# A change to a kernel

A Trainium2 kernel in raw Bass. Each change is traced through the code before it is run; then its result is given, and at the end why.

## The inputs

From the reference program:

~~~python
D_MODEL = 1024
BATCH = 1
SEQ = 2048
DEPTH = 2
EPS = 1e-6
GLA_HEADS = 4
GLA_DK = 64
GLA_DV = 128
GLA_GATE_RANK = 16
GLA_TAU = 16.0
GLA_CHUNK = 64
GLA_WIDTH = GLA_HEADS * GLA_DV
MLA_HEADS = 4
MLA_Q_RANK = 256
MLA_KV_RANK = 128
MLA_NOPE = 128
MLA_ROPE = 64
MLA_V = 128
MLA_QBLOCK = 128
MLA_WIDTH = MLA_HEADS * MLA_V
ROPE_THETA = 10000.0
SG_GROUPS = 8
SG_WIDTH = 2 * D_MODEL
SG_CHUNK = 128
N_EVEN = (DEPTH + 1) // 2
N_ODD = DEPTH // 2
EVEN_SPLITS = (GLA_HEADS * GLA_DK, GLA_HEADS * GLA_DK, GLA_WIDTH, GLA_GATE_RANK, GLA_GATE_RANK, GLA_WIDTH,
               MLA_Q_RANK, MLA_KV_RANK, MLA_ROPE, MLA_WIDTH)
EVEN_IN = sum(EVEN_SPLITS)
ODD_IN = 3 * SG_WIDTH
kernel_name = "hybrid_gla_mla_gmlp_encoder"
_drawn_inputs = setup_inputs
def setup_inputs(seed: int = 0) -> dict:
    key = jax.random.key(seed)
    ks = jax.random.split(key, 32)
    nrm = lambda k, shape, s: jax.random.normal(k, shape, jnp.float32) * s
    gain = lambda k, shape: 1.0 + nrm(k, shape, 0.02)
    D = D_MODEL
    x = nrm(ks[0], (BATCH, SEQ, D), 1.0)
    c = nrm(ks[1], (BATCH, D), 1.0)
    positions = jnp.arange(SEQ, dtype=jnp.int32)[None, :] + jax.random.randint(ks[2], (BATCH, 1), 0, 1024, jnp.int32)
    return {
        "x": x,
        "c": c,
        "positions": positions,
        "w_mod": nrm(ks[3], (DEPTH, D, 3 * D), 0.5 * D ** -0.5),
        "b_mod": nrm(ks[4], (DEPTH, 3 * D), 0.1),
        "g_pre": gain(ks[5], (DEPTH, D)),
        "g_post": gain(ks[6], (DEPTH, D)),
        "w_in_e": nrm(ks[7], (N_EVEN, D, EVEN_IN), D ** -0.5),
        "gla_w_gate_f": nrm(ks[8], (N_EVEN, GLA_GATE_RANK, GLA_HEADS * GLA_DK), GLA_GATE_RANK ** -0.5),
        "gla_b_gate_f": nrm(ks[9], (N_EVEN, GLA_HEADS * GLA_DK), 0.5),
        "gla_w_gate_b": nrm(ks[10], (N_EVEN, GLA_GATE_RANK, GLA_HEADS * GLA_DK), GLA_GATE_RANK ** -0.5),
        "gla_b_gate_b": nrm(ks[11], (N_EVEN, GLA_HEADS * GLA_DK), 0.5),
        "gla_g_norm": gain(ks[12], (N_EVEN, GLA_DV)),
        "mla_g_q": gain(ks[13], (N_EVEN, MLA_Q_RANK)),
        "mla_w_uq": nrm(ks[14], (N_EVEN, MLA_Q_RANK, MLA_HEADS * (MLA_NOPE + MLA_ROPE)), MLA_Q_RANK ** -0.5),
        "mla_g_kv": gain(ks[15], (N_EVEN, MLA_KV_RANK)),
        "mla_w_ukv": nrm(ks[16], (N_EVEN, MLA_KV_RANK, MLA_HEADS * (MLA_NOPE + MLA_V)), MLA_KV_RANK ** -0.5),
        "w_out_e": nrm(ks[17], (N_EVEN, GLA_WIDTH + MLA_WIDTH, D), (GLA_WIDTH + MLA_WIDTH) ** -0.5),
        "w_in_o": nrm(ks[18], (N_ODD, D, ODD_IN), D ** -0.5),
        "sg_g_norm": gain(ks[19], (N_ODD, SG_WIDTH)),
        "sg_b_norm": nrm(ks[20], (N_ODD, SG_WIDTH), 0.02),
        "sg_w_s": nrm(ks[21], (N_ODD, SG_GROUPS, SG_CHUNK, SG_CHUNK), SG_CHUNK ** -0.5),
        "sg_b_s": 1.0 + nrm(ks[22], (N_ODD, SG_GROUPS, SG_CHUNK), 0.1),
        "w_out_o": nrm(ks[23], (N_ODD, SG_WIDTH, D), SG_WIDTH ** -0.5),
    }
def setup_inputs(seed=0):
    import zlib
    import numpy as np
    out = dict(_drawn_inputs(seed))
    spreads = {}
    factors = {'g_pre': 3.381,
     'g_post': 6.079,
     'gla_g_norm': 8.0,
     'mla_g_q': 8.0,
     'mla_g_kv': 8.0,
     'sg_g_norm': 8.0,
     'sg_b_norm': 8.0,
     'sg_b_s': 2.708}
    for name, (base, spread) in spreads.items():
        noise = np.random.default_rng([zlib.crc32(name.encode()), seed]).standard_normal(out[name].shape)
        drawn = base * np.exp(spread * noise) if base else spread * noise
        out[name] = __import__('jax').numpy.asarray(drawn.astype(out[name].dtype))
    for name, factor in factors.items():
        out[name] = (out[name] * factor).astype(out[name].dtype)
    return out
~~~

## The kernel

This version passes the check below. Parts that the changes do not touch are left out, as marked.

~~~python
from contextlib import ExitStack
import numpy as np
import concourse.bass as bass
from concourse import mybir
F32 = mybir.dt.float32
F32R = mybir.dt.float32r
I32 = mybir.dt.int32
ALU = mybir.AluOpType
ACT = mybir.ActivationFunctionType
AX = mybir.AxisListType.X
ds = bass.ds
P = 128
D = 1024
S = 2048
KD = D // P
NT = S // P
NB = S // 512
EPS = 1e-6
TAU = 16.0
GH, DK, DV, RANK = 4, 64, 128, 16
MH, NOPE, ROPE, MV = 4, 128, 64, 128
QR, KVR = 256, 128
# ... lines 23 to 33 left out
N_TILES = 20
# ... lines 35 to 39 left out
def emit(nc, a, out):
# ... lines 41 to 51 left out
    with ExitStack() as ctx:
        def sem(name):
            return ctx.enter_context(nc.semaphore(name))
        def at(name, off, shape, dt=F32):
            return nc.alloc_sbuf_tensor_at(name, shape, dt, offset=off)
        K = 1024
# ... lines 58 to 67 left out
        zero = at("zero", base + 1632 + 8 * K, [P, 8])
# ... lines 69 to 90 left out
        PS = ctx.enter_context(nc.psum_tensor("PS", [P, 8, 512], F32))
# ... lines 92 to 256 left out
        s_pb = sem("s_pb")
# ... lines 258 to 278 left out
        NBLK = 4 * N_TILES
# ... lines 280 to 386 left out
        NG = 8
# ... lines 388 to 478 left out
        s_mm = sem("s_mm")
        s_ma = sem("s_ma")
        s_mb = sem("s_mb")
        s_las = [sem("s_las0"), sem("s_las1")]
        NU = 2 * NT
# ... lines 484 to 501 left out
        def level_store(sp, y):
            t, p = y // 2, y % 2
            sp.wait_ge(s_ma, 5 * y + 5)
            sp.wait_ge(s_mb, y + 1)
            sp.dma_start(gla_a[t, :, 2 * p:2 * p + 2, :], l_att[:, p, :, :]).then_inc(s_las[p], 16)
# ... lines 507 to 572 left out
        def level_across(act, y):
            t, p = y // 2, y % 2
            act.wait_ge(s_mm, y + 1)
            if t:
                act.wait_ge(s_las[p], 16 * t)
            for b in range(2):
                mine = slice(HB * b, HB * b + HB)
                op = act.activation(l_att[mine, p, :, HB * (1 - b):HB * (2 - b)], PS[mine, 2 + 2 * p:4 + 2 * p, NLV * HB:4 * P],
                                    ACT.Copy)
            op.then_inc(s_mb, 1)
# ... lines 583 to 588 left out
        s_bl = [sem("s_bl0"), sem("s_bl1")]
# ... lines 590 to 673 left out
        def proj_sp(sp):
# ... lines 675 to 688 left out
            for y in range(NU):
# ... lines 690 to 694 left out
                if y == NU - 3:
                    sp.wait_ge(s_wlo, N_TILES)
                    lat_consts(sp)
                    pos_load(sp, 0)
                if y == NU - 1:
                    sp.wait_ge(s_pb, 8 + NBLK - 2)
                    for t in range(2):
# ... lines 702 to 707 stand in the diff
                if n == -1:
# ... lines 709 to 713 left out
                if n >= 0:
# ... lines 715 to 724 stand in the diff
                    level_kq(sp, (y + 3) // 2, (y + 3) % 2)
                if n == -1:
                    back_decay(sp, 1)
        def proj_act(act):
# ... lines 729 to 732 left out
            for y in range(NU):
# ... lines 734 to 736 left out
                if n >= 0:
                    if n + 1 < NT:
# ... lines 739 to 750 stand in the diff
            for i in range(NG):
                gates_dve(dve, i)
            for y in range(NU):
# ... lines 754 to 790 left out
        M0 = H0
# ... lines 792 to 807 left out
        ckh = at("ckh", M0 + 79 * K, [P, S], F32R)
        ckl = at("ckl", M0 + 87 * K, [P, S], F32R)
        ck32 = at("ck32", M0 + 87 * K, [P, S])
        krh = at("krh", M0 + 95 * K, [P, S], F32R)
        krs = at("krs", M0 + 95 * K, [P, S])
        krl = at("krl", M0 + 103 * K, [P, S], F32R)
        kr32 = at("kr32", M0 + 103 * K, [P, S])
        wqh = at("wqh", M0 + 111 * K, [P, 2, D], F32R)
        wql = at("wql", M0 + 119 * K, [P, 2, D], F32R)
# ... lines 817 to 823 stand in the diff
        cosb = at("cosb", M0 + 171 * K, [P, 2, 512])
# ... lines 825 to 829 left out
        pos0 = at("pos0", M0 + 145 * K, [P, 512], I32)
# ... lines 831 to 839 stand in the diff
        s_pos, E_pos = s_gc, 80
# ... lines 841 to 845 left out
        s_pw = sem("s_pw")
        s_pkv, E_pkv = s_gmin, 4 * NG
        s_pwh = sem("s_pwh")
        s_pwl, E_pwl = s_ga, 6 * NG
# ... lines 850 to 877 left out
        s_mgz = sem("s_mgz")
# ... lines 879 to 884 stand in the diff
        Q_ORD = {n: o for o, n in enumerate(Q_COL)}
# ... lines 886 to 892 stand in the diff
            return 4 + n % 2
        def lat_load(sp, tb):
            if tb >= 2:
                sp.wait_ge(s_pl[tb % 2], 32)
            sp.dma_start(cq32[:, :, blk(tb)], projT[T_CQ:T_CQ + 2, :, blk(tb)].rearrange("n p c -> p n c")).then_inc(s_pl[tb % 2], 16)
            sp.dma_start(ck32[:, blk(tb)], projT[T_CKV, :, blk(tb)]).then_inc(s_pl[tb % 2], 16)
        def pos_load(sp, tb):
            if tb:
                sp.wait_ge(s_ang, N_ANG * (tb - 1) + 1)
            sp.dma_start((posi if tb else pos0)[:, :], a["pos"][:, blk(tb)].broadcast_to([P, 512])).then_inc(s_pos, 16)
        def lat_consts(sp):
# ... lines 904 to 909 stand in the diff
                    src = O_RKR + ROPE // 2 * ((half + r) % 2)
                    sp.dma_start(dst[half * 32:half * 32 + 32, :], projT[T_GA, src:src + 32, :]).then_inc(s_krl, 16)
        def nope_store(sp, tb, n):
            m = 4 * tb + n
            sp.wait_ge(s_qa, m + 1)
            sp.dma_start(q_all[0, :, n * S + tb * 512:n * S + (tb + 1) * 512], nst[:, n % 2, :]).then_inc(s_qn[n % 2], 16)
# ... lines 916 to 922 left out
        def lat_sp(sp, t):
# ... lines 924 to 928 left out
                nope_store(sp, (t - 2) // 4, (t - 2) % 4)
# ... lines 930 to 945 stand in the diff
            if ph == 0 and 1 <= tb:
                act.wait_ge(s_krd, E_krd + 4 * (tb - 1) + 3)
                act.activation(krh[:, blk(tb - 1)], kr32[:, blk(tb - 1)], ACT.Copy).then_inc(s_ph, 1)
            if t == 0:
                lat_weights_act(act)
            if ph == 0 and tb < NB:
# ... lines 952 to 954 left out
                act.activation(sqq[:, :, :], cq32[:, :, blk(tb)], ACT.Square).then_inc(s_psq, 1)
                act.activation(sqk[:, :], ck32[:, blk(tb)], ACT.Square).then_inc(s_psq, 1)
                act.activation(cqh[:, :, blk(tb)], cq32[:, :, blk(tb)], ACT.Copy).then_inc(s_ph, 1)
            if tb < NB and ph == (1 if tb else 2):
# ... lines 959 to 963 left out
                act.activation(sinb[:, tb % 2, :], ang, ACT.Sin, scale=mcol[:, 1:2]).then_inc(s_sin, 1)
                act.activation(absb[:, :], ang, ACT.Abs).then_inc(s_sin, 1)
                act.wait_ge(s_sin, E_sin + 3 * tb + 2)
                act.activation(cosb[:, tb % 2, :], absb[:, :], ACT.Sin, bias=mcol[:, 2:3], scale=-1.0).then_inc(s_sin, 1)
            if ph == 3 and tb < NB:
                act.wait_ge(s_pn, tb + 1)
# ... lines 970 to 976 stand in the diff
                tb, n = m // 4, NOPE_USE[m % 4]
# ... lines 978 to 980 left out
                act.activation(nst[:, m % 2, :], PS[:, l_bank(n), :], ACT.Copy).then_inc(s_qa, 1)
        def lat_dve(dve, t):
# ... lines 983 to 985 left out
            if ph == 0 and 1 <= tb:
                b = blk(tb - 1)
                dve.wait_ge(s_ph, 3 * tb)
                dve.tensor_tensor(krl[:, b], kr32[:, b], krh[:, b].bitcast(F32), ALU.subtract).then_inc(s_krd, 1)
            if ph == 0 and tb < NB:
# ... lines 991 to 993 left out
                dve.tensor_tensor(cql[:, :, b], cq32[:, :, b], cqh[:, :, b].bitcast(F32), ALU.subtract).then_inc(s_plo, 1)
            if ph == 1 and tb < NB:
# ... lines 996 to 999 left out
                dve.tensor_scalar(rq2[:, 1, r], PS[:, l_bank(0), 4:8], 1.0 / KVR, EPS, ALU.mult, ALU.add).then_inc(s_pr, 1)
# ... lines 1001 to 1004 left out
            if ph == 3 and tb < NB:
# ... lines 1006 to 1012 left out
                dve.tensor_tensor(kr32[:, b], kr32[:, b], krs[:, b], ALU.add).then_inc(s_krd, 1)
# ... lines 1014 to 1021 stand in the diff
# ... lines 1022 to 1066 left out
        def lat_pool(pool, t):
            if t >= 2:
                tb, part = (t + 2) // 4, (t + 2) % 4
# ... lines 1070 to 1077 left out
        def lat_pe(pe, t, part):
# ... lines 1079 to 1081 left out
            for n in LAT_USES[ph][part]:
                bank = PS[:, l_bank(n), :]
# ... lines 1084 to 1093 left out
                if n == 0:
                    pe.wait_ge(s_psq, 2 * tb + 2)
                    for u in range(4):
                        tok = slice(u * P, (u + 1) * P)
# ... lines 1098 to 1101 left out
                elif n == 2:
                    pe.wait_ge(s_pk, tb + 1)
                    for u in range(4):
                        mm = pe.matmul(bank[:, u * P:(u + 1) * P], rq2[:, 1, 4 * tb + u:4 * tb + u + 1].broadcast_to([P, P]),
                                       ident[:, :], start=True, stop=True)
                    mm.then_inc(s_prb, 1)
# ... lines 1108 to 1114 stand in the diff
                        pe.matmul(bank, wqh[:, k, c], cqh[:, k, blk(tb)], start=(k == 0), stop=False)
                        pe.matmul(bank, wqh[:, k, c], cql[:, k, blk(tb)], start=False, stop=False)
                        mm = pe.matmul(bank, wql[:, k, c], cqh[:, k, blk(tb)], start=False, stop=(k == 1))
# ... lines 1118 to 1122 left out
        def main_fk(sp, t):
            s, tok = t % 4, slice(t * P, (t + 1) * P)
# ... lines 1125 to 1128 left out
        def main_att(sp, t):
            for u in range(2):
                sp.wait_ge(s_las[u], 16 * (t + 1))
            sp.dma_start(attT[t % 4][:, :, :], gla_a[t, :, :, :]).then_inc(s_mla[t % 4], 16)
        def main_vs(sp, t):
            sp.wait_ge(s_bvs, 16 * (NT - t))
            sp.wait_ge(s_bss[(NT - 1 - t) % 2], 16 * ((NT - 1 - t) // 2 + 1))
            sp.dma_start(m_vs[t % 4][:, :], gla_vs[t, :, :]).then_inc(s_mla[t % 4], 16)
        def main_factors(act, t):
# ... lines 1138 to 1143 left out
            for h in range(2):
                act.activation(m_x[p][:, 1, h, :], m_fe[s][:, 1, h, :], ACT.Exp, bias=gtots[:, 2 + h, t:t + 1],
                               scale=-1.0 / TAU).then_inc(s_msx, 1)
                act.activation(m_x[p][:, 2, h, :], m_fe[s][:, 0, h, :], ACT.Exp, bias=gtots[:, h, t:t + 1],
                               scale=-1.0 / TAU).then_inc(s_msx, 1)
        def main_sp(sp):
# ... lines 1150 to 1161 left out
            def store(t):
# ... lines 1163 to 1171 stand in the diff
                stored(sp, j)
            load_z(0)
# ... lines 1174 to 1187 stand in the diff
                if t >= 2:
# ... lines 1189 to 1192 left out
        def main_act(act):
            def turned(t):
# ... lines 1195 to 1197 left out
                act.activation(m_kT[t % 2][:, :], PS[:, 6, 0:2 * P], ACT.Copy).then_inc(s_mkT, 1)
# ... lines 1199 to 1292 left out
        def main_pe(pe):
# ... lines 1294 to 1328 left out
            def sums(t):
# ... lines 1330 to 1332 left out
                elif t == 0:
                    pe.wait_ge(s_mm, NU)
                    pe.wait_ge(s_mb, NU)
# ... lines 1336 to 1346 left out
            for t in range(NT + 1):
# ... lines 1348 to 1350 left out
                if t:
# ... lines 1352 to 1364 stand in the diff
        qraw = at("qraw", M0 + 163 * K, [P, 2, 2, P])
        qsl = at("qsl", M0 + 165 * K, [P, 2, 3, P], F32R)
# ... lines 1367 to 1375 left out
        macc1 = at("macc1", M0 + 172 * K, [P, 3 * D])
        mw1 = at("mw1", M0 + 184 * K, [P, 2, 512])
        maccg = at("maccg", M0 + 159 * K, [P, D])
# ... lines 1379 to 1406 stand in the diff
        s_nm = sem("s_nm")
# ... lines 1408 to 1417 left out
        s_rz = sem("s_rz")
        s_ast = sem("s_ast")
# ... lines 1420 to 1430 stand in the diff
                pool.wait_ge(s_qr[u], 64 * NB)
# ... lines 1432 to 1434 left out
        def mod1_rows(sp):
            sp.wait_ge(s_mz, 3)
            sp.dma_start(macc1[0:1, :], a["bmod"][1:2, :]).then_inc(s_gp, 16)
            sp.dma_start(maccg[0:1, :], a["bmod"][0:1, 2 * D:]).then_inc(s_gp, 16)
# ... lines 1439 to 1442 left out
        def mod1_sum(dve, h, i, u):
            acc = maccg[:, u * 512:(u + 1) * 512] if h == MH - 1 else macc1[:, (2 * h + u) * 512:(2 * h + u + 1) * 512]
            dve.wait_ge(s_mw[u], i * 16 + 16 * (h * NP_ + KD // 2 + 1))
# ... lines 1446 to 1456 left out
        def mod1_end(dve):
            mod_end(dve, 1)
            for bank, m, j in ((1, 1, 0), (2, 1, 1), (3, 0, 0), (4, 0, 1)):
                g = gate[:, m, j * 512:(j + 1) * 512]
# ... lines 1461 to 1474 stand in the diff
                pe.wait_ge(s_exp, N * 4 + c + 5)
                pe.wait_ge(s_lo, N * 4 + c + 1)
                for j in range(4):
# ... lines 1478 to 1493 stand in the diff
                for k in range(4 * c, 4 * c + 4):
                    o, tok = PS[:, 6, 0:2 * P], slice(k * P, (k + 1) * P)
                    pe.matmul(o, vh[:, tok], pth[:, k, :], start=(k == 0), stop=False)
# ... lines 1497 to 1559 stand in the diff
            def exps(N, i, u, b):
# ... lines 1561 to 1563 left out
                act.activation(pb_[:, u, blk(b)], PS[:, b, :], ACT.Exp, bias=nm[:, u:u + 1],
                               scale=rq2[:, 0, ds(i * 2 + u, 1)], accum_out=rs4[:, u, b:b + 1]).then_inc(s_exp, 1)
            def his(N, J, u, c):
                act.wait_ge(s_T, N * 4 + c + 9)
# ... lines 1568 to 1611 stand in the diff
        def attn_dve(dve):
# ... lines 1613 to 1627 left out
            def los(N, u, c):
                dve.wait_ge(s_hi, N * 4 + c + 1)
                o = slice(4 * c, 4 * c + 4), slice(u * P, (u + 1) * P)
                dve.tensor_tensor(ptl[:, o[0], o[1]], PS[:, 4 + c % 2, :].rearrange("p (k q) -> p k q", k=4),
                                  pth[:, o[0], o[1]].bitcast(F32), ALU.subtract).then_inc(s_lo, 1)
            def shared(I):
                dve.wait_ge(s_rb, I + 2)
                dve.wait_ge(s_mlg, I * 16 + 16)
                dve.tensor_tensor(mzt[:, :], PS[:, 7, 0:2 * P], mzt[:, :], ALU.mult).then_inc(s_rz, 1)
            def outs(I):
                dve.wait_ge(s_rz, I + 2)
# ... lines 1639 to 1682 stand in the diff
            shared(MH * NP_ - 1)
            outs(MH * NP_ - 1)
            mod1_end(dve)
        def attn_pool(pool):
            def split(N, I, u):
                pool.wait_ge(s_qi[u], I * 16 + 16)
                pool.wait_ge(s_S, N * 4 + 4)
                pool.tensor_tensor(qsl[:, u, 0:3:2, :], qraw[:, u, :, :],
                                   zero[:, 0:1].unsqueeze(1).broadcast_to([P, 2, P]), ALU.add).then_inc(s_q, 1)
                pool.wait_ge(s_q, N * 3 + 7)
                pool.tensor_tensor(qsl[:, u, 1, :], qraw[:, u, 0, :], qsl[:, u, 0, :].bitcast(F32), ALU.subtract).then_inc(s_q, 1)
# ... lines 1694 to 1710 left out
        def attn_sp(sp):
# ... lines 1712 to 1725 left out
            def step(h, i, last):
                I = i + h * NP_
                for u in range(2):
                    if not last:
                        query(I * 2 + 2 + u, u)
                    mod1_load(sp, h, i, u)
                if not isinstance(i, int) or i:
                    store(h, i - 1, I - 1)
                elif h:
                    store(h - 1, NP_ - 1, I - 1)
                gates(h, i, I)
# ... lines 1737 to 1781 left out
        def tile_loop(eng, step, last=NT):
            with eng.Fori(O_G // 2 + 1, last // 2) as i:
                for u in range(2):
                    step(i * 2 + u, i, u)
# ... lines 1786 to 1792 stand in the diff
                sp.wait_ge(s_macc, 2 * KD + MH * NT)
            for k in range(OK[l]):
                c = o_c(l, k)
                if k == 2 and before:
# ... lines 1797 to 1814 left out
            def step(t, i, u):
                if not isinstance(t, int) or t < NT - 1:
                    load_f(t + 1, 1 - u)
                store(t - 2, u)
                load_x(t, u)
# ... lines 1820 to 1837 left out
        def out_act(act, l, between=None, after=None):
# ... lines 1839 to 1854 left out
            def squares(t, i, u, bank=None):
# ... lines 1856 to 1859 left out
                act.activation(o["y"][:, u, :], PS[:, b:b + 2, :].rearrange("p b f -> p (b f)"), ACT.Square,
                               scale=D ** -0.5, accum_out=ossq[:, u:u + 1]).then_inc(s_osq, 1)
            def step(t, i, u):
                split(t, i, u)
                squares(t - 2, i - 1, u)
# ... lines 1865 to 1877 left out
        def out_pool(pool, l, between=None):
# ... lines 1879 to 1894 left out
            def step(t, i, u):
                split(t, i, u)
                rstd(t - 2, i - 1, u)
# ... lines 1898 to 1915 left out
            def tile(t, i, u, bank=None):
                n, b = NT * l + t, 4 * u if bank is None else bank
                dve.wait_ge(s_or, n * 2 + 2)
                dve.scalar_tensor_tensor(o["y"][:, u, :], PS[:, b:b + 2, :].rearrange("p b f -> p (b f)"),
                                         ors[:, u:u + 1], gate[:, l, :], ALU.mult, ALU.mult).then_inc(s_oz, 1)
                dve.wait_ge(s_oz, n * 2 + 5)
                dve.wait_ge(s_ox[u], (i + NT // 2 * l) * 16 + 16)
                dve.tensor_tensor(o["y"][:, u, :], o["y"][:, u, :], o["x"][:, u, :], ALU.add).then_inc(s_oz, 1)
# ... lines 1924 to 1934 left out
        def out_pe(pe, l):
# ... lines 1936 to 1938 left out
            for k in range(OK[l]):
# ... lines 1940 to 1942 left out
                for t in range(O_G):
                    tok = slice(t * P, (t + 1) * P)
# ... lines 1945 to 1955 left out
            def tile(t, u):
                n = NT * l + t
                pe.wait_ge(s_ofl, o_f(l, t) + 1)
                if isinstance(t, int):
                    pe.wait_ge(s_oz, (NT * l + 2 * u) * 2 + 6)
                else:
                    pe.wait_ge(s_oz, n * 2 + 2)
                for k in range(OK[l]):
                    for half in range(2):
                        o, c = PS[:, 4 * u + half, :], slice(half * 512, half * 512 + 512)
                        pe.matmul(o, w["fh"][:, u, k, :], w["h"][:, k, c], start=(k == 0), stop=False)
                        pe.matmul(o, w["fh"][:, u, k, :], w["lo"][:, k, c], start=False, stop=False)
                        mm = pe.matmul(o, w["fl"][:, u, k, :], w["h"][:, k, c], start=False, stop=(k == OK[l] - 1))
                mm.then_inc(s_om, 1)
# ... lines 1970 to 2097 left out
        def v_pe(pe):
            def tile(n, t):
                pe.wait_ge(s_vev, n * NT + t + 1)
                tok, o = slice(t * P, (t + 1) * P), PS[:, t % 2, :]
                for k in range(KD):
                    if t == 0:
                        pe.wait_ge(s_vlo, n * KD + k + 1)
                    pe.matmul(o, hTh[:, k, tok], vsh[:, k, :], start=(k == 0), stop=False)
                    pe.matmul(o, hTh[:, k, tok], vsl[:, k, :], start=False, stop=False)
                    mm = pe.matmul(o, hTl[:, k, tok], vsh[:, k, :], start=False, stop=(k == KD - 1))
                    if t == NT - 1:
                        if k < KD - 1:
                            mm.then_inc(s_vk, 1)
                        else:
                            mm.then_inc(s_vp, 1)
                    elif k == KD - 1:
                        mm.then_inc(s_vp, 1)
# ... lines 2115 to 2136 left out
        uT = at("uT", X0 + 40 * K, [P, S])
        mT = at("mT", X0 + 48 * K, [P, S])
        sbias = at("sbias", X0 + 56 * K, [P, P])
        sgg = at("sgg", X0 + 57 * K + 768, [P, CT])
# ... lines 2141 to 2149 stand in the diff
        s_um, E_um = s_S, 8 + 4 * NT * MH
# ... lines 2151 to 2155 left out
        def uz_sp(sp):
            def load_v(c):
                sp.wait_ge(s_um, E_um + c * 4)
                sp.dma_start(vm[:, :, :], sg_v[:, ds(c * P, P)].rearrange("(t p) c -> p t c", p=P)).then_inc(s_uv, 16)
# ... lines 2160 to 2340 left out
def lay_out(x, c, positions, w_mod, b_mod, g_pre, g_post, w_in_e, gla_w_gate_f, gla_b_gate_f,
# ... lines 2342 to 2344 left out
    c_ = np.ascontiguousarray
    def tile(w, cols):
        return w[:, cols].reshape(-1, P, len(cols)).transpose(1, 0, 2).reshape(P, -1)
# ... lines 2348 to 2355 left out
    wT = np.stack([tile(we, t) for t in cols])
    w2 = np.zeros((2 * RANK, 4 * P), f)
    w2[:RANK, :2 * P] = gla_w_gate_f[0]
    w2[RANK:, 2 * P:] = gla_w_gate_b[0]
# ... lines 2360 to 2366 stand in the diff
    cst = np.concatenate([np.eye(P, dtype=f)] + [m.astype(f) for m in masks] +
                         [np.tile(inv, 4)[:, None], np.where(r(P) % ROPE < ROPE // 2, -1, 1).astype(f)[:, None],
                          np.full((P, 1), np.pi / 2, f)], axis=1)
    uz = [tile(w_in_o[0], o + P * n + r(P)) for n in range(CT) for o in (0, 2 * SGW)]
    return {
        "x": c_(x[0]), "cvec": c_(c[0].reshape(KD, P).T), "pos": c_(positions),
# ... lines 2373 to 2379 stand in the diff
        "sgg": c_(sg_g_norm[0].reshape(CT, P).T), "sgb": c_(sg_b_norm[0].reshape(CT, P).T),
        "sgw": c_(sg_w_s[0].transpose(2, 0, 1).reshape(P, SG_G * P)), "sgbs": c_(sg_b_s[0].reshape(1, SG_G * P)),
        "cst": c_(cst),
# ... lines 2383 to 2395 left out
~~~

## The check

Each version is built for the chip and then run in the instruction-level simulator with its race detector on. The run must end, and the outputs must be finite and agree with the reference within bounds. A version can fail by a data race, a semaphore race, a deadlock, NaN or inf, wrong values, a read of memory that it has not written, or a refusal by the build. The simulator fills memory that was never written with NaN and refuses most reads of bytes that still belong to an earlier tile. The race detector takes semaphore waits and drains, with what follows from them, as order. Queue order serves between TensorE's matmuls and transposes, except in the row-tile case below; on another engine it does not order a compute instruction's write after an earlier compute instruction's read, whatever the distance. It also counts as data races, when nothing orders them, two engines on one PSUM bank and 32-partition quadrant, reads included; two matmuls from different row tiles of one tiling mode into one bank and quadrant; and two Pool instructions in which different Q7 cores both read or both write the same 16 partitions, the cores being counted from each operand's start partition. A wait on an engine's compute instruction covers its earlier compute instructions. Most reads of SBUF or PSUM bytes last written under another tensor's name are refused, padding included.

## Change 1, to the kernel above

~~~diff
--- before.py
+++ after.py
@@ -702,6 +702,7 @@
                         main_fk(sp, t)
                 proj_store(sp, j)
                 if y == NU - 1:
+                    level_store(sp, y - 3)
                     for t in range(2):
                         main_att(sp, t)
                     main_vs(sp, 1)
@@ -715,10 +716,15 @@
                     if n + 1 < NT:
                         back_load(sp, n + 1)
                     back_store_v(sp, n)
+                if y == NU - 1:
+                    level_store(sp, y - 2)
+                    main_vs(sp, 0)
+                    sp.wait_ge(s_pb, 8 + NBLK)
+                    lat_weights(sp)
                 proj_store(sp, j + 1)
                 if n >= 0 and n + 2 < NT:
                     back_decay(sp, n + 2)
-                if y >= 3:
+                if 3 <= y < NU - 1:
                     level_store(sp, y - 3)
                 if y + 3 < NU:
                     level_fe(sp, (y + 3) // 2, (y + 3) % 2)
@@ -739,12 +745,13 @@
                         back_factors(act, n + 1)
                     back_values(act, n)
                 if y == NU - 1:
+                    level_across(act, y - 2)
                     for t in range(2):
                         main_factors(act, t)
                 proj_evict(act, j + 1)
                 if n == -1:
                     back_factors(act, 0)
-                if y >= 2:
+                if 2 <= y < NU - 1:
                     level_across(act, y - 2)
         def proj_dve(dve):
             gates_dve_start(dve)
@@ -817,7 +824,9 @@
         cq32 = at("cq32", M0 + 127 * K, [P, 2, S])
         cql = at("cql", M0 + 127 * K, [P, 2, S], F32R)
         cqh = at("cqh", M0 + 143 * K, [P, 2, S], F32R)
-        wq = at("wq", M0 + 79 * K, [P, 2, D])
+        wq = at("wq", M0 + 79 * K, [P, 2, 512])
+        wqn = at("wqn", M0 + 83 * K, [P, MH, QR])
+        wkn = at("wkn", M0 + 190 * K, [P, MH, KVR])
         nst = at("nst", M0 + 159 * K, [P, 2, 512])
         rst = at("rst", M0 + 163 * K, [P, 2, 512])
         rsw = at("rsw", M0 + 167 * K, [P, 2, 512])
@@ -831,9 +840,9 @@
         ang0 = at("ang0", M0 + 145 * K, [P, 512])
         turns0 = at("turns0", M0 + 147 * K, [P, 512])
         mturn0 = at("mturn0", M0 + 149 * K, [P, 512])
-        wkv = at("wkv", M0 + 188 * K, [P, MH, NOPE + MV])
-        wkh = at("wkh", M0 + 192 * K, [P, MH, NOPE], F32R)
-        wkl = at("wkl", M0 + 194 * K, [P, MH, NOPE], F32R)
+        wv = at("wv", M0 + 188 * K, [P, MH * MV])
+        wvh = at("wvh", M0 + 192 * K, [P, MH * MV], F32R)
+        wvl = at("wvl", M0 + 194 * K, [P, MH * MV], F32R)
         mcol = at("mcol", X0 + 69 * K + 576, [P, 8])
         rq2 = at("rq2", M0 + 196 * K + 32, [P, 2, NT])
         s_rot = sem("s_rot")
@@ -879,6 +888,8 @@
         s_mst = [sem("s_mst0"), sem("s_mst1")]
         s_mzl, E_mzl = s_ll, 16 * NT
         s_mla, E_mla = s_lk, 16 * NT // 2
+        s_wqr, E_wqr = s_bl[0], 32 * NT
+        s_fold, E_fold = s_bl[1], 16 * NT
         def blk(tb):
             return slice(tb * 512, (tb + 1) * 512)
         Q_COL = {1: 0, 3: 1, 4: 4, 5: 6, 6: 2, 7: 5, 8: 7, 9: 3}
@@ -886,7 +897,7 @@
         NOPE_USE, ROT_USE, SWAP_USE = (1, 3, 6, 9), (4, 7), (5, 8)
         LAT_USES = {1: ((0,), (1,)), 2: ((2, 3), (4,)), 3: ((5,), (6, 7)), 4: ((8,), (9,))}
         N_ANG = 11
-        POS_AT = {1: 1, 3: 2, 7: 3}
+        POS_AT = {3: 2, 7: 3}
         def lat_phase(t):
             return (t - 1) // 4, (t - 1) % 4 + 1
         def l_bank(n):
@@ -904,6 +915,10 @@
             sp.dma_start(mcol[:, 0:3], a["cst"][:, C_INVF:C_N]).then_inc(s_rot, 16)
             sp.dma_start(mcol[:, 3:5], a["gq"]).then_inc(s_rot, 16)
             sp.dma_start(mcol[:, 5:6], a["gkv"]).then_inc(s_rot, 16)
+        def lat_weights(sp):
+            sp.dma_start(wqn[:, :, :], a["wqn"]).then_inc(s_pw, 16)
+            sp.dma_start(wkn[:, :, :], a["wkn"]).then_inc(s_pw, 16)
+            sp.dma_start(wq[:, :, :], a["wq"]).then_inc(s_wqr, 16)
         def rope_keys(sp):
             for dst, r in ((kr32, 0), (krs, 1)):
                 for half in range(4):
@@ -930,16 +945,33 @@
             for r in range(2):
                 if t >= 4 + r and (t - r) % 4 == 0:
                     rope_store(sp, (t - r) // 4 - 1, r)
+        def fold_pe(pe):
+            pe.wait_ge(s_pw, 32)
+            pe.wait_ge(s_mm, NU)
+            pe.wait_ge(s_mb, NU)
+            for k in range(2):
+                for h in range(MH):
+                    mm = pe.matmul(PS[:, 3 + 2 * k, h * KVR:(h + 1) * KVR], wqn[:, h, k * P:(k + 1) * P], wkn[:, h, :],
+                                   start=True, stop=True)
+                mm.then_inc(s_fold, 1)
         def lat_weights_act(act):
             act.wait_ge(s_rot, 48)
-            act.wait_ge(s_pw, 16)
+            act.wait_ge(s_wqr, E_wqr + 16)
             for k in range(2):
-                act.activation(wqh[:, k, :], wq[:, k, :], ACT.Identity, bias=zero[:, 0:1], scale=mcol[:, 3 + k:4 + k]).then_inc(s_pwh, 1)
+                act.activation(wqh[:, k, 512:], wq[:, k, :], ACT.Identity, bias=zero[:, 0:1], scale=mcol[:, 3 + k:4 + k]).then_inc(s_pwh, 1)
+            for k in range(2):
+                act.wait_ge(s_fold, E_fold + k + 1)
+                act.activation(wqh[:, k, 0:512], PS[:, 3 + 2 * k, :], ACT.Identity, bias=zero[:, 0:1], scale=mcol[:, 3 + k:4 + k]
+                               ).then_inc(s_pwh, 1)
         def lat_weights_dve(dve):
             dve.wait_ge(s_rot, 48)
             for k in range(2):
                 dve.wait_ge(s_pwh, k + 1)
-                dve.scalar_tensor_tensor(wql[:, k, :], wq[:, k, :], mcol[:, 3 + k:4 + k], wqh[:, k, :].bitcast(F32),
+                dve.scalar_tensor_tensor(wql[:, k, 512:], wq[:, k, :], mcol[:, 3 + k:4 + k], wqh[:, k, 512:].bitcast(F32),
+                                         ALU.mult, ALU.subtract).then_inc(s_pwl, 1)
+            for k in range(2):
+                dve.wait_ge(s_pwh, k + 3)
+                dve.scalar_tensor_tensor(wql[:, k, 0:512], PS[:, 3 + 2 * k, :], mcol[:, 3 + k:4 + k], wqh[:, k, 0:512].bitcast(F32),
                                          ALU.mult, ALU.subtract).then_inc(s_pwl, 1)
         def lat_act(act, t):
             tb, ph = t // 4, t % 4
@@ -970,7 +1002,7 @@
                 act.activation(ckh[:, blk(tb)], ck32[:, blk(tb)], ACT.Copy).then_inc(s_ph, 1)
             if t == 5:
                 act.wait_ge(s_pkv, E_pkv + 16)
-                act.activation(wkh[:, :, :], wkv[:, :, 0:NOPE], ACT.Copy).then_inc(s_pwh, 1)
+                act.activation(wvh[:, :], wv[:, :], ACT.Copy).then_inc(s_pwh, 1)
         def lat_evict(act, t):
             if 2 <= t:
                 m = t - 2
@@ -1014,8 +1046,8 @@
                 dve.wait_ge(s_ph, 3 * tb + 2)
                 dve.tensor_tensor(ckl[:, b], ck32[:, b], ckh[:, b].bitcast(F32), ALU.subtract).then_inc(s_plo, 1)
             if t == 6:
-                dve.wait_ge(s_pwh, 3)
-                dve.tensor_tensor(wkl[:, :, :], wkv[:, :, 0:NOPE], wkh[:, :, :].bitcast(F32), ALU.subtract).then_inc(s_pwl, 1)
+                dve.wait_ge(s_pwh, 5)
+                dve.tensor_tensor(wvl[:, :], wv[:, :], wvh[:, :].bitcast(F32), ALU.subtract).then_inc(s_pwl, 1)
             if 1 <= t <= NT:
                 tb, ph = lat_phase(t)
                 r = ph - 3
@@ -1108,7 +1140,7 @@
                 else:
                     if n == 1:
                         if tb == 0:
-                            pe.wait_ge(s_pwl, E_pwl + 2)
+                            pe.wait_ge(s_pwl, E_pwl + 4)
                         pe.wait_ge(s_plo, 2 * tb + 1)
                     c = slice(Q_COL[n] * P, (Q_COL[n] + 1) * P)
                     for k in range(2):
@@ -1163,9 +1195,6 @@
                 sp.wait_ge(s_mgz, t + 1)
                 sp.dma_start(mixT[0:GH, :, t * P:(t + 1) * P].rearrange("h p c -> p h c"), og[:, t % 2, :, :]
                              ).then_inc(s_mst[t % 2], 16)
-            main_vs(sp, 0)
-            level_store(sp, NU - 3)
-            sp.dma_start(wq[:, :, :], a["wq"]).then_inc(s_pw, 16)
             lat_load(sp, 0)
             level_store(sp, NU - 2)
             for j in (NBLK - 2, NBLK - 1):
@@ -1174,14 +1203,15 @@
             load(2)
             level_store(sp, NU - 1)
             load_z(1)
+            for u in range(2):
+                sp.wait_ge(s_las[u], 16 * NT)
+            pos_load(sp, 1)
             rope_keys(sp)
             load(3)
             load_z(2)
             load_z(3)
             lat_load(sp, 1)
-            sp.dma_start(wkv[:, :, :], a["wkv"]).then_inc(s_pkv, 16)
-            for u in range(2):
-                sp.wait_ge(s_las[u], 16 * NT)
+            sp.dma_start(wv[:, :], a["wvl"].rearrange("p h c -> p (h c)")).then_inc(s_pkv, 16)
             for t in range(NT + 2):
                 if t + 4 < NT:
                     load(t + 4)
@@ -1352,13 +1382,15 @@
                     sums(t - 1)
                 if t < NT:
                     outputs(t)
+                if t == 0:
+                    fold_pe(pe)
                 if t + 1 < NT:
                     turn(t + 1)
                 if t:
                     spread(t - 1)
                 lat_pe(pe, t, 1)
-        kvh = [at("kvh%d" % s, M0 + 32 * s * K, [P, 2, S], F32R) for s in range(2)]
-        kvl = [at("kvl%d" % s, M0 + (32 * s + 16) * K, [P, 2, S], F32R) for s in range(2)]
+        mvh = at("mvh", M0, [P, MH, S], F32R)
+        mvl = at("mvl", M0 + 32 * K, [P, MH, S], F32R)
         pb_ = at("pb_", M0 + 111 * K, [P, 2, S])
         pth = at("pth", M0 + 127 * K, [P, NT, 2 * P], F32R)
         ptl = at("ptl", M0 + 143 * K, [P, NT, 2 * P], F32R)
@@ -1379,28 +1411,21 @@
         s_kp = sem("s_kp")
         s_kh = sem("s_kh")
         s_kl = sem("s_kl")
-        def piece_pe(pe, h, n, bank):
-            if bank == 7 and 8 * h + n > 8:
-                pe.wait_ge(s_kl, 8 * h + n)
-            if n < 4:
-                pe.matmul(PS[:, bank, :], wkh[:, h, :], ckh[:, blk(n)], start=True, stop=False)
-                pe.matmul(PS[:, bank, :], wkh[:, h, :], ckl[:, blk(n)], start=False, stop=False)
-                mm = pe.matmul(PS[:, bank, :], wkl[:, h, :], ckh[:, blk(n)], start=False, stop=True)
-            else:
-                for t in range(4):
-                    tok, o = slice((4 * n - 16 + t) * P, (4 * n - 15 + t) * P), PS[:, bank, t * P:(t + 1) * P]
-                    pe.matmul(o, ckh[:, tok].bitcast(F32), wkv[:, h, NOPE:], start=True, stop=False)
-                    mm = pe.matmul(o, ckl[:, tok].bitcast(F32), wkv[:, h, NOPE:], start=False, stop=True)
-            mm.then_inc(s_kp, 1)
-        def piece_at(part, h, n):
-            return part[h % 2][:, n // 4, blk(n % 4)]
-        def piece_act(act, h, n, bank):
-            act.wait_ge(s_kp, 8 * h + n + 1)
-            act.activation(piece_at(kvh, h, n), PS[:, bank, :], ACT.Copy).then_inc(s_kh, 1)
-        def piece_dve(dve, h, n, bank):
-            dve.wait_ge(s_kh, 8 * h + n + 1)
-            dve.tensor_tensor(piece_at(kvl, h, n), PS[:, bank, :], piece_at(kvh, h, n).bitcast(F32), ALU.subtract
-                              ).then_inc(s_kl, 1)
+        def piece_pe(pe, n):
+            if n >= 2:
+                pe.wait_ge(s_kl, n - 1)
+            bank, tok = PS[:, 6 + n % 2, :], slice(n * P, (n + 1) * P)
+            pe.matmul(bank, ckh[:, tok], wvh[:, :], start=True, stop=False)
+            pe.matmul(bank, ckl[:, tok], wvh[:, :], start=False, stop=False)
+            pe.matmul(bank, ckh[:, tok], wvl[:, :], start=False, stop=True).then_inc(s_kp, 1)
+        def piece_act(act, n):
+            act.wait_ge(s_kp, n + 1)
+            act.activation(mvh[:, :, n * P:(n + 1) * P], PS[:, 6 + n % 2, :].rearrange("p (h c) -> p h c", h=MH), ACT.Copy
+                           ).then_inc(s_kh, 1)
+        def piece_dve(dve, n):
+            dve.wait_ge(s_kh, n + 1)
+            dve.tensor_tensor(mvl[:, :, n * P:(n + 1) * P], PS[:, 6 + n % 2, :].rearrange("p (h c) -> p h c", h=MH),
+                              mvh[:, :, n * P:(n + 1) * P].bitcast(F32), ALU.subtract).then_inc(s_kl, 1)
         s_qi = [sem("s_qi0"), sem("s_qi1")]
         s_q = sem("s_q")
         s_S = sem("s_S")
@@ -1420,11 +1445,9 @@
         NP_ = NT // 2
         def heads(eng, step):
             for h in range(MH):
-                step(h, 0, False)
-                if h < MH - 1:
-                    step(h, 1, True)
-                with eng.Fori(2 if h < MH - 1 else 1, NP_) as i:
-                    step(h, i, False)
+                step(h, 0)
+                with eng.Fori(1, NP_) as i:
+                    step(h, i)
         def mod1_start(pool):
             for u in range(2):
                 pool.wait_ge(s_qn[u], 32 * NB)
@@ -1461,14 +1484,13 @@
                 dve.tensor_tensor(g, PS[:, bank, :], g, ALU.mult).then_inc(s_mod, 1)
         def attn_pe(pe):
             def scores(h, N, u, banks):
-                kh, kl = kvh[h % 2][:, 0, :], kvl[h % 2][:, 0, :]
                 pe.wait_ge(s_q, N * 3 + 9)
                 for b in banks:
                     pe.wait_ge(s_exp, N * 4 + b + 1)
                     o, c = PS[:, b, :], blk(b)
-                    pe.matmul(o, qsl[:, u, 0, :], kh[:, c], start=True, stop=False)
-                    pe.matmul(o, qsl[:, u, 0, :], kl[:, c], start=False, stop=False)
-                    pe.matmul(o, qsl[:, u, 1, :], kh[:, c], start=False, stop=False)
+                    pe.matmul(o, qsl[:, u, 0, :], ckh[:, c], start=True, stop=False)
+                    pe.matmul(o, qsl[:, u, 0, :], ckl[:, c], start=False, stop=False)
+                    pe.matmul(o, qsl[:, u, 1, :], ckh[:, c], start=False, stop=False)
                     pe.matmul(o, qsl[:, u, 2, :], krh[:, c], start=False, stop=False)
                     pe.matmul(o, qsl[:, u, 2, :], krl[:, c], start=False, stop=True).then_inc(s_S, 1)
             def turn(N, u, c):
@@ -1478,16 +1500,14 @@
                     mm = pe.transpose(PS[:, 4 + c % 2, j * P:(j + 1) * P], pb_[:, u, (4 * c + j) * P:(4 * c + j + 1) * P],
                                       ident[:, :])
                 mm.then_inc(s_T, 1)
-            def shares(I, kl):
+            def shares(I):
                 pe.wait_ge(s_dg, I * 2 + 4)
                 pe.wait_ge(s_rz, I + 1)
-                if kl is not None:
-                    pe.wait_ge(s_kl, kl)
                 for u in range(2):
                     mm = pe.matmul(PS[:, 7, u * P:(u + 1) * P], ones[:, :], diag[:, u, :], start=True, stop=True)
                 mm.then_inc(s_rb, 1)
             def values(h, I, c):
-                vh, vl = kvh[h % 2][:, 1, :], kvl[h % 2][:, 1, :]
+                vh, vl = mvh[:, h, :], mvl[:, h, :]
                 if c == 0:
                     pe.wait_ge(s_oe, I + 1)
                 pe.wait_ge(s_lo, I * 8 + 4 + c + 3)
@@ -1497,63 +1517,63 @@
                     pe.matmul(o, vh[:, tok], ptl[:, k, :], start=False, stop=False)
                     mm = pe.matmul(o, vl[:, tok], pth[:, k, :], start=False, stop=(k == NT - 1))
                 mm.then_inc(s_O, 1)
-            def step(h, i, fill):
+            def step(h, i):
                 I = i + h * NP_
                 first = isinstance(i, int) and i == 0
+                opening = h == 0 and first
+                hb = h - 1 if first else h
                 for u in range(2):
                     N = i * 2 + (h * NT + u)
-                    turned = not (h == 0 and first and u == 0)
-                    before = not (h == 0 and first)
-                    hb = h - 1 if first else h
-                    def piece(n):
-                        if fill:
-                            if 4 * u + n in (0, 6):
-                                pe.wait_ge(s_rz, I + u)
-                            piece_pe(pe, h + 1, 4 * u + n, 7)
                     def turn_if(c):
-                        if turned:
+                        if u or not opening:
                             turn(N - 1, 1 - u, c)
                     def values_if(c):
-                        if before:
+                        if not opening:
                             values(hb, I - 1, c)
+                    def pieces(*ns):
+                        if opening:
+                            for n in ns:
+                                piece_pe(pe, n)
                     for b in range(2):
                         scores(h, N, u, (b,))
                         turn_if(b)
-                    piece(0)
+                    if u:
+                        pieces(8, 9)
                     scores(h, N, u, (2,))
                     if u == 0:
                         turn_if(2)
-                    piece(1)
+                    else:
+                        pieces(10, 11)
                     scores(h, N, u, (3,))
                     if u == 0:
                         turn_if(3)
                         values_if(0)
-                        piece(2)
                         values_if(1)
+                        pieces(*range(8))
                     else:
-                        if before:
-                            shares(I - 1, 8 * (h + 1) + 6 if fill else None)
+                        if not opening:
+                            shares(I - 1)
+                        pieces(12, 13)
                         values_if(2)
                         turn_if(2)
+                        pieces(14)
                         values_if(3)
-                        piece(2)
                         turn_if(3)
-                    piece(3)
+                        pieces(15)
+                if opening:
+                    pe.wait_ge(s_kl, NT)
             pe.wait_ge(s_mog, NT)
             pe.wait_ge(s_mor, NT)
             pe.wait_ge(s_qa, 4 * NB)
             pe.wait_ge(s_qd, 6 * NB)
             pe.wait_ge(s_plo, 2 * NB)
-            pe.wait_ge(s_pwl, E_pwl + 3)
-            for n in range(8):
-                piece_pe(pe, 0, n, n)
-            pe.wait_ge(s_kl, 8)
+            pe.wait_ge(s_pwl, E_pwl + 5)
             pe.wait_ge(s_krd, E_krd + 4 * NB)
             heads(pe, step)
             for c in range(4):
                 turn(MH * NT - 1, 1, c)
                 if c == 3:
-                    shares(MH * NP_ - 1, None)
+                    shares(MH * NP_ - 1)
                 values(MH - 1, MH * NP_ - 1, c)
             mod1_pe(pe)
         def attn_act(act):
@@ -1568,44 +1588,46 @@
                 act.wait_ge(s_O, J * 4 + (c + 1 if u == 0 else 4))
                 act.activation(pth[:, 4 * c:4 * c + 4, u * P:(u + 1) * P], PS[:, 4 + c % 2, :].rearrange("p (k q) -> p k q", k=4),
                                ACT.Copy).then_inc(s_hi, 1)
-            def step(h, i, fill):
+            def step(h, i):
                 I = i + h * NP_
+                opening = h == 0 and isinstance(i, int) and i == 0
                 for u in range(2):
                     N = i * 2 + (h * NT + u)
-                    turned = not (h == 0 and isinstance(i, int) and i == 0 and u == 0)
-                    def piece(n):
-                        if fill:
-                            piece_act(act, h + 1, 4 * u + n, 7)
                     def hi(c):
-                        if turned:
+                        if u or not opening:
                             his(N - 1, I - 1 + u, 1 - u, c)
+                    def pieces(*ns):
+                        if opening:
+                            for n in ns:
+                                piece_act(act, n)
                     hi(0)
                     hi(1)
-                    piece(0)
                     if u == 0:
                         hi(2)
-                        piece(1)
                         hi(3)
+                        pieces(0, 1)
                         exps(N, i, u, 0)
+                        pieces(2)
                         exps(N, i, u, 1)
-                        piece(2)
+                        pieces(3)
                         exps(N, i, u, 2)
+                        pieces(4)
                         exps(N, i, u, 3)
+                        pieces(5, 6, 7)
                     else:
-                        piece(1)
+                        pieces(8, 9, 10, 11)
                         exps(N, i, u, 0)
+                        pieces(12)
                         hi(2)
                         exps(N, i, u, 1)
-                        piece(2)
+                        pieces(13, 14)
                         exps(N, i, u, 2)
                         hi(3)
+                        pieces(15)
                         exps(N, i, u, 3)
-                    piece(3)
             act.wait_ge(s_qa, 4 * NB)
             act.wait_ge(s_krd, E_krd + 4 * NB)
             act.wait_ge(s_plo, 2 * NB)
-            for n in range(8):
-                piece_act(act, 0, n, n)
             heads(act, step)
             for c in range(4):
                 his(MH * NT - 1, MH * NP_ - 1, 1, c)
@@ -1639,44 +1661,44 @@
                 dve.wait_ge(s_O, I * 4 + 8)
                 dve.wait_ge(s_ast, I * 16 + 16)
                 dve.tensor_tensor(ost[:, :], PS[:, 6, 0:2 * P], mzt[:, :], ALU.mult).then_inc(s_oe, 1)
-            def step(h, i, fill):
+            def step(h, i):
                 I = i + h * NP_
+                opening = h == 0 and isinstance(i, int) and i == 0
                 for u in range(2):
                     N = i * 2 + (h * NT + u)
-                    first = h == 0 and isinstance(i, int) and i == 0
-                    def piece(n):
-                        if fill:
-                            piece_dve(dve, h + 1, 4 * u + n, 7)
                     def lo(c):
-                        if not (first and u == 0):
+                        if u or not opening:
                             los(N - 1, 1 - u, c)
+                    def pieces(*ns):
+                        if opening:
+                            for n in ns:
+                                piece_dve(dve, n)
                     maximum(N, i, u, 0)
                     lo(0)
                     maximum(N, i, u, 1)
                     lo(1)
-                    piece(0)
+                    if u:
+                        pieces(8, 9)
                     maximum(N, i, u, 2)
                     if u == 0:
                         lo(2)
-                        piece(1)
                         maximum(N, i, u, 3)
                         lo(3)
-                        piece(2)
+                        pieces(*range(8))
                     else:
-                        piece(1)
+                        pieces(10, 11)
                         maximum(N, i, u, 3)
-                        if not first:
+                        if not opening:
                             shared(I - 1)
+                        pieces(12)
                         lo(2)
-                        if not first:
+                        if not opening:
                             outs(I - 1)
-                        piece(2)
+                        pieces(13, 14)
                         lo(3)
+                        pieces(15)
                     sums(N, u)
-                    piece(3)
                     mod1_sum(dve, h, i, u)
-            for n in range(8):
-                piece_dve(dve, 0, n, n)
             heads(dve, step)
             for c in range(4):
                 los(MH * NT - 1, 1, c)
@@ -1786,7 +1808,7 @@
         def out_sp(sp, l, out, between=None, before=None, after=None):
             feat, res, w, o = (mixT, sgT)[l], (a["x"], x1)[l], a[("woe", "woo")[l]], O_W[l]
             if l == 0:
-                sp.wait_ge(s_kp, 8 * MH)
+                sp.wait_ge(s_kp, NT)
             for k in range(2):
                 sp.dma_start(o["wr"][:, k, :], w[k]).then_inc(s_owr[k], 16)
             if l == 0:
@@ -2141,9 +2163,9 @@
         sgb = at("sgb", X0 + 57 * K + 832, [P, CT])
         sw = at("sw", X0 + 66 * K, [P, SG_G * P])
         s_ur, E_ur = s_vr, 16 * NV
-        s_uc, E_uc = s_kp, 8 * MH
-        s_us, E_us = s_kh, 8 * MH
-        s_uv, E_uv = s_kl, 8 * MH
+        s_uc, E_uc = s_kp, NT
+        s_us, E_us = s_kh, NT
+        s_uv, E_uv = s_kl, NT
         s_uvn, E_uvn = s_qi[0], 16 * NT * MH // 2
         s_uu, E_uu = s_qi[1], 16 * NT * MH // 2
         s_uz, E_uz = s_q, 6 + 3 * NT * MH
@@ -2360,7 +2382,8 @@
     b2 = np.concatenate([gla_b_gate_f[0], gla_b_gate_b[0]]).reshape(4, P).T
     qo = (NOPE + ROPE) * r(MH)[:, None]
     rp = NOPE + r(ROPE)
-    wq = np.concatenate([(qo + r(NOPE)).ravel(), (qo + rp).ravel(), (qo + np.roll(rp, ROPE // 2)).ravel()])
+    wq = np.concatenate([(qo + rp).ravel(), (qo + np.roll(rp, ROPE // 2)).ravel()])
+    wuq, wukv = mla_w_uq[0].reshape(QR, MH, NOPE + ROPE), mla_w_ukv[0].reshape(KVR, MH, NOPE + MV)
     j, i = np.meshgrid(r(P) % HB, r(HB), indexing="ij")
     masks = [((j // (2 * s) == i // (2 * s)) & (j // s != i // s)) for s in LEVELS[1:]] + [i == j]
     inv = f(1) / (10000.0 ** (r(0, ROPE, 2) / ROPE)).astype(f)
@@ -2373,7 +2396,8 @@
         "wmod": c_(w_mod), "bmod": c_(b_mod), "gpre": c_(g_pre.reshape(2, KD, P).transpose(2, 0, 1)), "gpost": c_(g_post),
         "wT": c_(wT), "w2": w2, "b2": c_(b2), "gnorm": c_(gla_g_norm[0][:, None]),
         "gq": c_(mla_g_q[0].reshape(2, P).T), "gkv": c_(mla_g_kv[0][:, None]),
-        "wq": c_(tile(mla_w_uq[0], wq).reshape(P, 2, D)), "wkv": c_(mla_w_ukv[0].reshape(P, MH, NOPE + MV)),
+        "wq": c_(tile(mla_w_uq[0], wq).reshape(P, 2, 512)), "wqn": c_(wuq[:, :, :NOPE].transpose(2, 1, 0)),
+        "wkn": c_(wukv[:, :, :NOPE].transpose(2, 1, 0)), "wvl": c_(wukv[:, :, NOPE:]),
         "woe": c_(w_out_e[0].reshape(KD, P, D)), "woo": c_(w_out_o[0].reshape(CT, P, D)),
         "wv": c_(np.stack([tile(w_in_o[0], SGW + 512 * n + r(512)) for n in range(4)])),
         "wuz": c_(np.stack(uz)),
~~~

### Trace

1. Hunks in order.
 - `proj_sp`: at y=31, `level_store(28)` goes before `main_att`. `level_store(29)`, `main_vs(0)`, a wait `s_pb` 8+NBLK and `lat_weights` are added.
 - `proj_act`: `level_across(29)` goes before `main_factors`.
 - Buffers: `wq` shrinks to 4 KiB; `wqn`, `wkn`, `wv`, `wvh`, `wvl` are new.
 - `s_wqr`, `s_fold` reuse `s_bl`; `POS_AT` loses key 1.
 - `fold_pe` writes banks 3 and 5; weight splits run in two parts; the `s_pwl` wait becomes +4.
 - `main_sp`: the `s_las` waits and `pos_load(1)` move up.
 - Attention: `mvh`/`mvl` replace `kvh`/`kvl`; 16 pieces run in the opening step on banks 6 and 7; scores read `ckh`/`ckl`.
 - `out_sp` and `E_uc`, `E_us`, `E_uv` use NT; host arrays change.

2. Level moves. `level_store(28)` needs `s_mb` 29, which `level_across(28)` gives at ACT y=30. `level_store(29)` needs 30, from the call now early at y=31. `level_across(29)` has p=1, t=14 and waits `s_las[1]` 224: fifteen minus one stores, y=1 to 27, all issued by SP y=30. `main_att` for t=0 and 1 needs `s_las` 16 and 32, long since issued. Does any producer of `s_mm` 30 wait for `proj_evict(j + 1)`? Its place in step y=31 is left out; no cycle is visible.

3. SP now blocks on `s_pb` 8+80 before `proj_store(j + 1)`. `main_sp` only waits for the stores of j=78 and 79, which y=31 makes. The last projection needs the eviction of 77, which ACT reaches at y=30, before `main_factors`; the `main_fk` loads for `main_factors` are issued before this wait. The staging waits are left out; no cycle appears in print.

4. Placement in offsets from M0. `wq`: 2·512·4 = 4 KiB, 79 to 83. `wqn`: 4·256·4 = 4 KiB, 83 to 87. `ck32` starts at 87. `wv` 188 to 190, `wkn` 190 to 192, `wvh` 192 to 194, `wvl` 194 to 196, `rq2` from 196 KiB + 32 bytes. None overlap. `ckh` covers 79 to 87: its first block overwrites `wq` at t=3 on ACT behind `s_pn` 1, a DVE increment after the weight subtraction. Its third block covers `wqn` at t=11; ACT has waited `s_fold`, which follows PE's reads. The tenant of 190 to 192 during projection is left out; the new load is preceded by all projection matmuls through `s_pb`.

5. Counts. `s_pw` receives 32 from `wqn` and `wkn`, and `fold_pe` waits for exactly 32, so partial DMA counts cannot pass. `wq` has a separate semaphore. The bases E_wqr=512 and E_fold=256 differ on the two `s_bl` semaphores; the increments behind them are left out, so neither base can be checked. `s_pwh` runs 2 for rotary columns, 2 for folded columns, 1 for `wvh`: DVE waits 1, 2, 3, 4, 5. `s_pwl` totals 5; PE waits +4 before the first query tile and +5 before attention.

6. Fold arithmetic. `wqn[:, h, k*P...]` has NOPE on partitions and 128 ranks; `wkn[:, h, :]` has NOPE and 128. The output is Wuq·Wuk^T per head, four 128-column slices in one 2 KiB bank. Each is a single matmul, so `start=True` clearing the bank's bits loses nothing, as the Trainium skill's PSUM page describes: bits clear, data stay. Scaling by `mcol` 3+k applies the query gain to rank rows. `Q_COL` 0 to 3 address folded columns and 4 to 7 the rotary ones; `wqh[:, k, 512:]` matches. Keys become `ckh`/`ckl`, which the old code already used as the latent input to `wkh`, so the product is algebraically the same.

7. Could PE write bank 5 or 3 while ACT or DVE reads the fold? For n=1 at t=1, `l_bank` gives 5, and `s_pwl` +4 precedes the matmul; n=0 uses 4. Bank 3's next writer in `sums` or `outputs` is left out; from the end of t=1 the same +4 wait covers it. Before the fold, `s_mm` and `s_mb` at NU are waited, the pair that `sums(0)` uses for the level banks. Whether those cover every level reader lies in left-out lines.

8. `pos_load(1)` waits `s_ang` 1, the first angle step of block 0. ACT consumes the angles at t=2. Loads 0 to 2 and gates 0 and 1 are already issued, so tile work before t=2 does not need SP's later loads. `s_ang` 1 also shows the first position load was used, so the increments of `s_pos` do not mix. The `s_las` waits follow all level stores in issue order and close.

9. Opening pieces. Piece n uses bank 6+n%2 and waits `s_kl` n−1, which is DVE's piece n−2, itself behind ACT's `s_kh`. First trips: PE issues scores 0 to 3, then pieces 0 to 7. ACT takes 0 and 1, `exps` 0, piece 2; DVE finishes four maxima, then takes 0 to 7. Piece 2 waits `s_kl` 1; reachable.
 Second half: PE pieces 8, 9 follow turns 0, 1; ACT takes 8 to 11 after `hi(1)`; DVE takes 8, 9 before maximum 2. Piece 10 needs 9, piece 11 needs 10: both reachable before scores 3. Piece 12 needs 11 and 13 needs 12, DVE's 10 and 11 after maximum 2. Piece 14 needs 13: DVE's 12, ACT's 12 after `exps` 0, with scores 3 already issued. Piece 15 needs 14: DVE's 13 after `lo(2)`, ACT's after `exps` 1. PE then waits 16. No cycle.

10. Data of pieces: the output has tokens on partitions and (h c) columns; `mvh[:, h, k*P...]` is then tokens by MV, the stationary operand `values` needs. `values` and `shares` first use banks 6 and 7 after `s_kl` 16. `mvh` and `mvl` span 0 to 64 KiB, the old span, though 32 to 64 is written earlier than before. PE's retained waits `s_mog` and `s_mor` at NT come before `s_kp`; owners of that range are left out.

11. `heads` now calls `step(h, i)`; PE, ACT and DVE all have that form. `attn_sp`'s step keeps `last`, whose meaning differs from the old fill flag, and its caller is left out.

12. `out_sp` waits `s_kp` 16, now reached in the first head while `ckh` stays live to the end. Does `wr` sit on `ckh`? `wr` holds two 1024-column rows, 8 KiB if fp32; its offset is left out. The piece weights occupy exactly 188 to 196, above `mw1` at 184 to 188, and are dead after 16 pieces. No printed overlap exists. The bases `E_uc`, `E_us`, `E_uv` equal the new totals of 16.

13. Weighing. No printed line fails. The riskiest new access is the fold in banks 3 and 5, closed by `s_mm`/`s_mb` before and `s_pwl` +4 after. Residual risk lies in the `s_bl` bases, the early loads and the longer life of `ckh`. The forecast is a pass.

Verdict before the run: it passes the check (chance of passing: 70 in 100).

### Result

The version passed the check. It also gave the right result on a Trainium2 chip.

## Why change 1 passed

A near version deadlocked:

~~~text
DeadlockException: Deadlock detected!
simulate(): machine quiescent with 27 timeline(s) still parked — deadlock:
  core 0 I-17053: parked on SemWait { wait: SyncWait { sync_type: semaphore, id: 210, ant_name: Some("s_kp"), wait_mode: sem_ge_imm, wait_value: Some(48), wait_reg: None }, receive_overhead_ns: 29 }
  core 0 I-18600: parked on SemWait { wait: SyncWait { sync_type: semaphore, id: 216, ant_name: Some("s_S"), wait_mode: sem_ge_reg, wait_value: None, wait_reg: Some("SP_tmp_2106") }, receive_overhead_ns: 0 }
[cut]
~~~

From that version to this one:

~~~diff
--- before.py
+++ after.py
@@ -2164,7 +2164,7 @@
         sw = at("sw", X0 + 66 * K, [P, SG_G * P])
         s_ur, E_ur = s_vr, 16 * NV
-        s_uc, E_uc = s_kp, 8 * MH
-        s_us, E_us = s_kh, 8 * MH
-        s_uv, E_uv = s_kl, 8 * MH
+        s_uc, E_uc = s_kp, NT
+        s_us, E_us = s_kh, NT
+        s_uv, E_uv = s_kl, NT
         s_uvn, E_uvn = s_qi[0], 16 * NT * MH // 2
         s_uu, E_uu = s_qi[1], 16 * NT * MH // 2
~~~

The easiest place to break was the reuse of the piece semaphores as counters in the later phase. `piece_pe`, `piece_act` and `piece_dve` each increment once per piece. The old code ran 8 pieces in each of 4 heads, 32 in all; the new code runs `pieces` only when `opening`, for n = 0 to 15, so each semaphore ends at 16. The bases follow: `s_uc, E_uc = s_kp, NT`, and the same for `s_kh` and `s_kl`.

The near version kept `8 * MH`, which is 32. Its message shows a wait for `s_kp` at 48, which is 32 + 16: likely a wait for the first load on `s_uc`. Sixteen pieces plus one DMA increment of 16 give 32, so the wait stays parked. The second parked wait, on `s_S`, is likely `sp.wait_ge(s_um, E_um + c * 4)` in `load_v`, because `s_um` is `s_S`; work stuck behind the first wait never raises it.

The rule is from the code and the message: a reused semaphore's base must equal the increments already made. The Trainium skill adds that a DMA raises its semaphore by 16.

The trace in hindsight. The forecast was right. Step 12 decided it: the three bases match the new total of 16, though step 13 ranked the fold in banks 3 and 5 as riskiest. Step 12 has a false statement. Step 12: "The piece weights occupy exactly 188 to 196"; `wv` takes 188 to 190 KiB, `wvh` and `wvl` 192 to 196, while 190 to 192 holds `wkn`, used by the fold. The recounts in steps 2, 5 and 9 hold. Steps 2, 3, 4, 5, 7, 10, 11 and 12 left points on lines not printed. The passing run settles for the checker the doubts on the `s_bl` bases, the early loads and the longer life of `ckh`, and the chip gave the right result.

To carry over. When a change alters how often a semaphore is incremented, recount its final value and compare it with every later wait and base that reuses that semaphore under another name.
